# A change to a kernel

A Trainium2 kernel in Tile. Each change is traced through the code before it is run; then its result is given, and at the end why.

## The inputs

From the reference program:

~~~python
D_MODEL = 1024
BATCH = 1
SEQ = 512
DEPTH = 1
N_HEADS = 8
HEAD_DIM = 64
D_ATT = N_HEADS * HEAD_DIM
IDX_HEADS = 8
IDX_DIM = 32
TOPK_MAX = 256
Q_BLOCK = 128
D_RNN = 1024
RNN_BLOCKS = 16
RNN_BW = D_RNN // RNN_BLOCKS
CONV_W = 4
LRU_C = 8.0
D_FF = 2816
EPS = 1e-6
SPLITS = (D_ATT, HEAD_DIM, HEAD_DIM, IDX_HEADS * IDX_DIM, IDX_DIM, IDX_HEADS,
          D_RNN, D_RNN, D_MODEL, D_MODEL)
N_IN = sum(SPLITS)
kernel_name = "hybrid_dsa_rglru_macaron"
_drawn_inputs = setup_inputs
def setup_inputs(seed: int = 0) -> dict:
    key = jax.random.key(seed)
    ks = jax.random.split(key, 24)
    f32 = jnp.float32
    def w(k, shape, fan_in):
        return jax.random.normal(k, shape, f32) * (fan_in ** -0.5)
    def gain(k, shape):
        return 1.0 + 0.01 * jax.random.normal(k, shape, f32)
    u = jax.random.uniform(ks[13], (DEPTH, D_RNN), f32, minval=0.9, maxval=0.999)
    a0 = u ** (1.0 / LRU_C)
    lam = jnp.log(a0) - jnp.log1p(-a0)
    return {
        "x": jax.random.normal(ks[0], (BATCH, SEQ, D_MODEL), f32),
        "ffn1_norm": gain(ks[1], (DEPTH, D_MODEL)),
        "ffn1_wg": w(ks[2], (DEPTH, D_MODEL, D_FF), D_MODEL),
        "ffn1_wu": w(ks[3], (DEPTH, D_MODEL, D_FF), D_MODEL),
        "ffn1_wd": w(ks[4], (DEPTH, D_FF, D_MODEL), D_FF),
        "mix_norm": gain(ks[5], (DEPTH, D_MODEL)),
        "w_in": w(ks[6], (DEPTH, D_MODEL, N_IN), D_MODEL),
        "conv_w": w(ks[7], (DEPTH, CONV_W, D_RNN), CONV_W),
        "conv_b": 0.01 * jax.random.normal(ks[8], (DEPTH, D_RNN), f32),
        "rg_wa": w(ks[9], (DEPTH, RNN_BLOCKS, RNN_BW, RNN_BW), RNN_BW),
        "rg_ba": 0.01 * jax.random.normal(ks[10], (DEPTH, D_RNN), f32),
        "rg_wx": w(ks[11], (DEPTH, RNN_BLOCKS, RNN_BW, RNN_BW), RNN_BW),
        "rg_bx": 0.01 * jax.random.normal(ks[12], (DEPTH, D_RNN), f32),
        "rg_lam": lam,
        "w_att_proj": w(ks[14], (DEPTH, D_ATT, D_MODEL), D_ATT),
        "w_rnn_proj": w(ks[15], (DEPTH, D_RNN, D_MODEL), D_RNN),
        "w_out": w(ks[16], (DEPTH, D_MODEL, D_MODEL), D_MODEL),
        "ffn2_norm": gain(ks[17], (DEPTH, D_MODEL)),
        "ffn2_wg": w(ks[18], (DEPTH, D_MODEL, D_FF), D_MODEL),
        "ffn2_wu": w(ks[19], (DEPTH, D_MODEL, D_FF), D_MODEL),
        "ffn2_wd": w(ks[20], (DEPTH, D_FF, D_MODEL), D_FF),
        "final_norm": gain(ks[21], (D_MODEL,)),
    }
def setup_inputs(seed=0):
    import zlib
    import numpy as np
    out = dict(_drawn_inputs(seed))
    spreads = {}
    factors = {'ffn1_norm': 8.0,
     'mix_norm': 7.183,
     'conv_b': 12.101,
     'rg_ba': 64.0,
     'rg_bx': 64.0,
     'ffn2_norm': 55.463,
     'final_norm': 30.109}
    for name, (base, spread) in spreads.items():
        noise = np.random.default_rng([zlib.crc32(name.encode()), seed]).standard_normal(out[name].shape)
        drawn = base * np.exp(spread * noise) if base else spread * noise
        out[name] = __import__('jax').numpy.asarray(drawn.astype(out[name].dtype))
    for name, factor in factors.items():
        out[name] = (out[name] * factor).astype(out[name].dtype)
    return out
~~~

## The kernel

This version passes the check below. Parts that the changes do not touch are left out, as marked.

~~~python
from contextlib import ExitStack
import numpy as np
import concourse.bass as bass
import concourse.tile as tile
from concourse import mybir
from concourse._compat import with_exitstack
from concourse.masks import make_identity
F32 = mybir.dt.float32
F32R = mybir.dt.float32r
AF = mybir.ActivationFunctionType
ALU = mybir.AluOpType
P = 128
S = 512
D = 1024
KD = D // P
DFF = 2816
KF = DFF // P
NH = 8
HD = 64
TOPK = 128
QB = 128
NQ = S // QB
EPS = 1e-6
NEG = -3.0e38
TAKEN = -3.4e38
SPLIT = -3.2e38
ENGINES = {mybir.EngineType.PE, mybir.EngineType.DVE, mybir.EngineType.Activation, mybir.EngineType.Pool, mybir.EngineType.SP}
CHUNKS = ((0, 7), (7, 14), (14, 22))
EARLY, LATE, SLACK, HEADS = 0.3, 1.0, 0.0, 3
FD, FA = 1.08, 1.0
LEAD = 1
SLACKI = 2.5
GROUP = 4
AS = 3
HI, LO = 0.0, 2.0
SLOTS = 44
QLAG = 10.0
WARM = 8
GATES, SIDE = 1, (1, 2)
V_G1, V_GM, V_G2, V_GF = 0, 8, 16, 24
V_CW, V_CB, V_BA, V_BX, V_LAM = 32, 64, 72, 80, 88
NV = 96
class Plan:
    HOP = 0.15
    def __init__(self):
        self.clear()
    def clear(self):
        self.time = dict.fromkeys(("PE", "DVE", "ACT", "POOL", "SP", "DMA"), 0.0)
        self.ready, self.read, self.table = {}, {}, None
        self.live = {}
    def engine(self, which, engine):
        return Planned(self, which, engine)
    def add(self, which, cost, outs, ins):
        start = self.time[which]
        for i in ins:
            start = max(start, self.ready.get(i.name, -1.0) + self.HOP)
        for o in outs:
            start = max(start, self.ready.get(o.name, -1.0), self.read.get(o.name, -1.0))
        end = self.time[which] = start + cost
        for i in ins:
            self.read[i.name] = max(end, self.read.get(i.name, 0.0))
        for o in outs:
            self.ready[o.name] = end
    def copy(self, out, src):
        size = int(np.prod(out.shape)) * 4
        self.add("SP", 0.65, (), (src,))
        if out.shape[0] == P:
            for n in (self.ready, self.read):
                self.time["SP"] = max(self.time["SP"], n.get(out.name, 0.0))
        self.time["DMA"] = max(self.time["DMA"], self.time["SP"]) + size / 3.4e5
        self.ready[out.name] = self.read[src.name] = self.time["DMA"] + (2.0 if out.shape[0] == P else QLAG)
    def take(self, tag, tile):
        self.live.setdefault(tag, {})[tile.name] = False
        return tile
    def drop(self, *tiles):
        for held in self.live.values():
            for t in tiles:
                if t.name in held:
                    held[t.name] = True
    def free(self, tag, bufs):
        held, now = self.live.setdefault(tag, {}), self.time["PE"]
        for n in [n for n, dropped in held.items() if dropped and self.read.get(n, 0.0) + self.HOP < now]:
            del held[n]
        return bufs - len(held)
class Planned:
    TABLES = {"Exp": "exp", "Tanh": "exp", "Silu": "silu", "Sqrt": "sqrt", "Sigmoid": "sigmoid"}
    def __init__(self, plan, which, engine):
        self.plan, self.which, self.engine = plan, which, engine
    def cost(self, name, aps, args):
# ... lines 90 to 107 left out
    def dma_start(self, out, src):
        self.plan.copy(out, src)
        return self.engine.dma_start(out, src)
    def __getattr__(self, name):
        call = getattr(self.engine, name)
        def emit(*args, **kw):
            given = list(args) + list(kw.values())
            aps = [a for a in given if hasattr(a, "space")]
            outs = aps[:1] + ([kw["accum_out"]] if "accum_out" in kw else [])
            if name == "tensor_tensor_reduce":
                outs.append(args[-1])
            self.plan.add(self.which, self.cost(name, aps, given), outs, aps[1:])
            return call(*args, **kw)
        return emit
@with_exitstack
def hybrid_kernel(ctx, tc, xt, vec, w1u, w1d, wm, wki, wrg, watt, wrnn, wout, w2u, w2d, out):
    nc = tc.nc
    plan = Plan()
    V, A = plan.engine("DVE", nc.vector), plan.engine("ACT", nc.scalar)
    G, T = plan.engine("POOL", nc.gpsimd), plan.engine("PE", nc.tensor)
    Q = plan.engine("SP", nc.sync)
    const = ctx.enter_context(tc.tile_pool(name="const", bufs=1))
    resid = ctx.enter_context(tc.tile_pool(name="resid", bufs=1))
    yp = ctx.enter_context(tc.tile_pool(name="yp", bufs=16))
    big = ctx.enter_context(tc.tile_pool(name="big", bufs=SLOTS))
    ptp = ctx.enter_context(tc.tile_pool(name="ptp", bufs=1))
    raw = ctx.enter_context(tc.tile_pool(name="raw", bufs=3))
    wsp = ctx.enter_context(tc.tile_pool(name="wsp", bufs=3))
    tmp = ctx.enter_context(tc.tile_pool(name="tmp", bufs=4))
    patt = ctx.enter_context(tc.tile_pool(name="patt", bufs=3))
    small = ctx.enter_context(tc.tile_pool(name="small", bufs=4))
    psp = ctx.enter_context(tc.tile_pool(name="psp", bufs=4, space=bass.MemoryType.PSUM))
    f = lambda ap: ap.bitcast(F32)
    cnt = [0]
    def nm(s):
        cnt[0] += 1
        return f"{s}_{cnt[0]}"
    def slot(dt=F32, name="s"):
        return plan.take("slot", big.tile([P, S], dt, tag="slot", name=nm(name)))
    def work(name="t", cols=S):
        return tmp.tile([P, cols], F32, tag="tmp", name=nm(name))
    def awork(name="a"):
        return patt.tile([P, S], F32, tag="att", name=nm(name))
    def psum(tag="mm"):
        return psp.tile([P, S], F32, tag=tag, name=nm(tag))
    def psaux():
        return psum("aux")
    vt = const.tile([P, NV], F32, name="vt")
    x = [resid.tile([P, S], F32, name=f"x{k}") for k in range(KD)]
    ident = const.tile([P, P], F32, name="ident")
    mean = const.tile([P, P], F32, name="mean")
    epst = const.tile([P, 1], F32, name="epst")
    acc = resid.tile([P, S], F32, name="acc")
    rstd = resid.tile([P, S], F32, name="rstd")
    def col(base, k):
        return vt[:, base + k:base + k + 1]
    WMAX = KD * P
    pool_lo = [False]
    def wtiles(cols):
        r = raw.tile([P, WMAX], F32, tag="raw", name=nm("wr"))[:, :cols]
        h = wsp.tile([P, WMAX], F32R, tag="wh", name=nm("wh"))[:, :cols]
        l = wsp.tile([P, WMAX], F32R, tag="wl", name=nm("wl"))[:, :cols]
        return r, h, l
    def wsplit(r, h, l):
        n, t = h.shape[1] / 1e3, plan.time
        if not pool_lo[0] or t["ACT"] + n / 1.2 < t["DVE"] + n / 1.92 + HI:
            A.activation(h, r, AF.Copy)
        else:
            V.tensor_copy(h, r)
        if not pool_lo[0] or t["DVE"] + n / 0.96 + LO < t["POOL"] + n * 2.25:
            V.tensor_sub(l, r, f(h))
        else:
            G.tensor_sub(l, r, f(h))
    def wload(src, cols):
        r, h, l = wtiles(cols)
        Q.dma_start(r, src)
        wsplit(r, h, l)
        return h, l
    def mm3(ps, w, c, y, start, stop):
        h, l = w
        yh, yl = y
        T.matmul(ps, h[:, c], yh, start=start, stop=False)
        T.matmul(ps, h[:, c], yl, start=False, stop=False)
        T.matmul(ps, l[:, c], yh, start=False, stop=stop)
    def gemm(ps, w, ys, ks, first=True, last=True, m=P):
        n = len(ks)
        for i, k in enumerate(ks):
            mm3(ps, w, slice(i * m, (i + 1) * m), ys[k], first and i == 0, last and i == n - 1)
    def split(src, h, l):
        A.activation(h, src, AF.Copy)
        V.tensor_sub(l, src, f(h))
    def square(k, sq, E):
        if E is A:
            A.activation(sq, x[k], AF.Square)
        else:
            E.tensor_mul(sq, x[k], x[k])
    def norm_tile(k, g, E=A):
        if k == 0:
            square(k, acc, E)
        else:
            sq = work("sq")
            square(k, sq, E)
            V.tensor_add(acc, acc, sq)
        yh = yp.tile([P, S], F32R, tag="y", name=nm("yh"))
        yl = yp.tile([P, S], F32R, tag="y", name=nm("yl"))
        A.activation(yh, x[k], AF.Copy, scale=col(g, k))
        V.scalar_tensor_tensor(yl, x[k], col(g, k), f(yh), op0=ALU.mult, op1=ALU.subtract)
        return yh, yl
    def waits(which, *tiles, aux=0, att=0, slots=0, key=None):
        return which, tiles, aux, att, slots, key
    def norm_steps(*sums, blocks=range(NQ)):
        pc, n = psaux(), len(blocks)
        for i, a in enumerate(sums):
            if i:
                yield waits("PE", a)
            for j, b in enumerate(blocks):
                T.matmul(pc[:, j * QB:(j + 1) * QB], a[:, b * QB:(b + 1) * QB], mean, start=i + j == 0,
                         stop=i == len(sums) - 1 and j == n - 1)
        yield waits("ACT", pc)
        sd = small.tile([P, NQ], F32, tag="st", name=nm("sd"))[:, :n]
        A.activation(sd, pc.rearrange("p (b c) -> p b c", c=QB)[:, :n, 0], AF.Sqrt, bias=epst)
        yield waits("DVE", sd)
        rs = small.tile([P, NQ], F32, tag="m8", name=nm("rs"))[:, :n]
        V.reciprocal(rs, sd)
        yield waits("PE", rs)
        pb = psaux()[:, :n * QB]
        for j in range(n):
            T.transpose(pb[:, j * QB:(j + 1) * QB], rs[:, j:j + 1].to_broadcast([P, P]), ident)
        yield waits("ACT", pb)
        A.activation(rstd[:, blocks[0] * QB:(blocks[-1] + 1) * QB], pb, AF.Copy)
    def norm_rest(steps):
        for _ in steps:
            pass
    def ffn_act(pg, pu):
        tg, tu = work("tg"), work("tu")
        V.tensor_mul(tg, pg, rstd)
        A.activation(tg, tg, AF.Silu)
        V.tensor_mul(tu, pu, rstd)
        V.tensor_mul(tu, tu, tg)
        hh, hl = slot(F32R, "hh"), slot(F32R, "hl")
        split(tu, hh, hl)
        return hh, hl
    def ffn_up(y, wu, n0, hs):
        for n in range(n0, KF):
            tag = ("aux", "mm")[n % 2]
            pg, pu = psum(tag), psum(tag)
            gemm(pg, wload(wu[n, 0], KD * P), y, range(KD))
            if n == 0:
                norm = norm_steps(acc)
                for _ in range(3):
                    next(norm)
            gemm(pu, wload(wu[n, 1], KD * P), y, range(KD))
            if n == 0:
                norm_rest(norm)
            hs.append(ffn_act(pg, pu))
    def ffn_down(hs, wd, done, tiles=KD):
        for n in range(tiles):
            po = psum(("mm", "aux")[n % 2])
            for a, b in CHUNKS:
                w = wload(wd[n, :, a * P:b * P], (b - a) * P)
                gemm(po, w, hs, range(a, b), first=a == 0, last=b == KF)
            V.scalar_tensor_tensor(x[n], po, 0.5, x[n], op0=ALU.mult, op1=ALU.add)
            done(n)
# ... lines 271 to 276 left out
    WS = [wtiles(KD * P) for _ in range(3)]
    WP = [psum() for _ in range(3)]
# ... lines 279 to 281 left out
    warm = small.tile([P, 1], F32, tag="st", name="warm")
    A.activation(warm, epst, AF.Silu)
    CH = 2
# ... lines 285 to 300 left out
    norm = norm_steps(acc)
# ... lines 302 to 312 left out
    cc = const.tile([P, 8], F32, name="cc")
    lam = vt[:, V_LAM:V_LAM + 8]
    A.activation(z, lam, AF.Abs)
    A.activation(e, z, AF.Exp, scale=-1.0)
    V.tensor_scalar(z, e, 2.0, None, op0=ALU.add)
# ... lines 318 to 326 left out
    V.scalar_tensor_tensor(cc, cc, 2.0, z, op0=ALU.mult, op1=ALU.add)
    V.tensor_scalar(cc, cc, -8.0, None, op0=ALU.mult)
    hb = vt[:, V_BX:V_BX + 8]
    V.tensor_scalar(hb, hb, 0.5, None, op0=ALU.mult)
    rgw = {}
    def gate_weights(t):
        yield waits("PE", slots=2)
        r, w = slot(F32, "gr")[:, :2 * P], slot(F32R, "gw")
        h, l = w[:, :2 * P], w[:, 2 * P:3 * P]
        Q.dma_start(r, wrg[t])
        yield waits("ACT", r)
        A.activation(h, r, AF.Copy)
        for b in range(2):
            o, c = slice(b * 64, (b + 1) * 64), slice(b * P, (b + 1) * P)
            G.tensor_sub(l[o, :], r[o, c], f(h[o, c]))
        plan.drop(r)
        rgw[t] = h, l
    plan.clear()
    follow = []
    AM, ready = {}, set()
    def aux():
        return plan.take("aux", psaux())
    def att(name):
        return plan.take("att", awork(name))
    def due(item, slack=None):
        if item[0] is None:
            return True
        which, tiles, na, nt, ns, key = item[0]
        now = plan.time["PE"]
        if which == "SP":
            item[0] = None
            return False
        if key and key not in ready:
            return False
        if na > plan.free("aux", 4) or nt > plan.free("att", 3) or ns > plan.free("slot", SLOTS):
            return False
        if slack is not None and which != "PE" and plan.time[which] > now + slack * (1 + (which == "ACT") * AS):
            return False
        margin = EARLY if which != "PE" else -LATE
        return all(plan.ready.get(t.name, 0.0) + plan.HOP <= now + margin for t in tiles)
    def advance(items, item):
        try:
            item[0] = next(item[1])
            return True
        except StopIteration:
            items.remove(item)
            return False
    found = []
    def masks():
        first = slot(F32, "am")
        G.memset(first[:, :QB], 0.0)
        G.affine_select(out=first[:, :QB], in_=first[:, :QB], pattern=[[-1, QB]], base=0,
                        channel_multiplier=1, compare_op=ALU.is_ge, fill=-NEG)
        yield waits("PE", KI, key="KI")
        steps = [(qb, h) for qb in range(1, NQ) for h in range(8)]
        ams, pls, rls = {}, {}, {}
        for n in range(len(steps) + 4):
            if n >= 4:
# ... lines 385 to 389 left out
                if h == 0:
                    yield waits("DVE", rl, slots=1)
                    am = ams[qb] = slot(F32, "am")
                    V.tensor_scalar(am[:, :nk], rl[:, :nk], w, None, op0=ALU.mult)
# ... lines 394 to 404 left out
            if 2 <= n < len(steps) + 2:
                qb, h = steps[n - 2]
                nk = (qb + 1) * QB
                pl = pls.pop((qb, h))
                yield waits("ACT", pl, att=1)
                rl = rls[qb, h] = att("rl")
                A.activation(rl[:, :nk], pl[:, :nk], AF.Relu)
                plan.drop(pl)
            if n < len(steps):
                qb, h = steps[n]
                nk = (qb + 1) * QB
                yield waits("PE", QI[h], aux=1, key=h + 1)
                pl = pls[qb, h] = aux()
                T.matmul(pl[:, :nk], QI[h][:, qb * QB:(qb + 1) * QB], KI[:, :nk], start=True, stop=True)
# ... lines 419 to 421 left out
    def top_keys():
        for _ in range(1, NQ):
# ... lines 424 to 428 left out
            for r in range(TOPK // 8):
                m8 = small.tile([P, 8], F32, tag="m8", name=nm("m8"))
# ... lines 431 to 436 left out
    def head(qb, half, j, out, before):
        am = AM[qb]
        nk = (qb + 1) * QB
        nw = max(nk, 2 * QB)
        qs = slice(qb * QB, (qb + 1) * QB)
        h = half * 4 + j
        KH, KL = KV
        vvv = VV[0].rearrange("p (b c) -> p b c", c=P)
        yield waits("PE", QS[h], KL, aux=1)
        sc = aux()
        T.matmul(sc[:, :nw], QS[h][:, qs], KH[:, :nw], start=True, stop=False)
        T.matmul(sc[:, :nw], QS[h][:, qs], KL[:, :nw], start=False, stop=True)
        yield waits("DVE", sc, am, att=1)
        pm = att("pm")
        st = small.tile([P, 4], F32, tag="st", name=nm("st"))
# ... lines 452 to 464 left out
        V.tensor_scalar(pm[:, :nk], pm[:, :nk], st[:, 2:3], None, op0=ALU.mult)
        yield waits("PE", pm, aux=1)
        pt = aux()
        for b in range(qb + 1):
            T.transpose(pt[:, b * QB:(b + 1) * QB], pm[:, b * QB:(b + 1) * QB], ident)
        plan.drop(pm)
        yield waits("ACT", pt, key=before)
        if not out:
            out["n"] = 0
            for k in ("pth", "ptl"):
                out[k] = ptp.tile([P, NQ * S], F32R, tag=k, name=nm(k)).rearrange("p (b c) -> p b c", c=S)
# ... lines 476 to 483 left out
        if out["n"] < 4:
            return
        yield waits("PE", ptl, aux=1)
        po = aux()
        for b in range(qb + 1):
            T.matmul(po, vvv[:, b, :], pth[:, b, :], start=b == 0, stop=False)
            T.matmul(po, vvv[:, b, :], ptl[:, b, :], start=False, stop=b == qb)
        if qb == NQ - 1 and half:
            plan.drop(VV[0])
        yield waits("ACT", po, att=1)
        ready.add((qb, half))
        lo = att("lo")
# ... lines 496 to 505 left out
    def tick():
        for item in list(follow):
# ... lines 508 to 510 left out
        while moved:
# ... lines 512 to 518 left out
            for item in sorted(active, key=lambda i: -i[2]):
                if due(item, item[3]):
                    moved = advance(active, item) or moved
    def idle():
        plan.time["PE"] += 3 * S / 2.4e3
        idles.append(1)
        assert len(idles) < 500, [(i[0], i[1]) for i in follow + active]
        tick()
    idles = []
    jobs = []
    def dense(src, n, ys, then, m=P, before=None):
        jobs.append((src, n, ys, then, m) + ((before,) if before else ()))
    def run_jobs():
        raws, ws = [], []
        def fetch():
            if len(raws) < len(jobs):
                src, n, _, _, m = jobs[len(raws)][:5]
                t = wtiles(KD * P)
                Q.dma_start(t[0][:, :n * m], src)
                raws.append(t)
        def prepare():
            if len(ws) < len(jobs):
                n, m = jobs[len(ws)][1], jobs[len(ws)][4]
                r, h, l = raws[len(ws)]
                if m == P:
                    wsplit(r[:, :n * P], h[:, :n * P], l[:, :n * P])
                else:
                    v = lambda t, w: t[:, :n * w].rearrange("p (k c) -> p k c", c=w)
                    rv, hv = v(r, m), v(h, P)
                    A.activation(hv[:, :, 0:m], rv, AF.Copy)
                    A.activation(hv[:, :, m:64], rv[:, :, 0:64 - m], AF.Copy)
                    V.tensor_sub(hv[:, :, 64:64 + m], rv, f(hv[:, :, 0:m]))
                ws.append((h, l))
        for n in range(3):
            fetch()
        for n in range(2):
            prepare()
            fetch()
        for i, (src, n, ys, then, m, *starts) in enumerate(jobs):
            follow.extend([None, start()] for start in starts)
            ps = psum()
            for k in range(n):
                if m == P:
                    mm3(ps, ws[i], slice(k * P, (k + 1) * P), ys[k], k == 0, k == n - 1)
                else:
                    if k:
                        T.matmul(ps[:m, :], ws[i][0][:, k * P:k * P + m], ys[k][1], start=False, stop=False)
                    T.matmul(ps[:64 + m, :], ws[i][0][:, k * P:k * P + 64 + m], ys[k][0], start=k == 0, stop=k == n - 1)
                    if not k:
                        T.matmul(ps[:m, :], ws[i][0][:, k * P:k * P + m], ys[k][1], start=False, stop=False)
                if k == 1:
                    prepare()
                    fetch()
                if k == n - 1:
                    ws[i] = None
                    follow.append([waits("DVE", ps), then(ps)])
                tick()
        while follow:
            idle()
    wi = const.tile([P, NQ * 8], F32, name="wi")
    KI = slot(F32R, "KI")
    QI = []
    for k in ("pth", "ptl"):
        q = ptp.tile([P, NQ * S], F32R, tag=k, name=nm("QI"))
        QI.extend(q[:, j * S:(j + 1) * S] for j in range(4))
    KV, VV, QS = [], [], []
    gates, ATT, rnn, hrec, RN, SGR, SGA, M, MS, y2 = [], [], [], [], [], [], [], [], [], []
    def index_key(ps):
        yield waits("DVE", rstd)
        kw, kl = work("kw"), work("kl")
        V.tensor_mul(kl[:40, :], ps[64:104, :], rstd[64:104, :])
        V.tensor_mul(kw[:40, :], ps[:40, :], rstd[:40, :])
        V.tensor_add(kw[:40, :], kw[:40, :], kl[:40, :])
        yield waits("PE", kw, aux=1)
        pw = aux()
        for b in range(NQ):
            T.transpose(pw[:, b * 8:(b + 1) * 8], kw[32:40, b * QB:(b + 1) * QB], ident[32:40, 32:40])
        for g in range(2):
            A.activation(KI[32 * g:32 * g + 32, :], kw[0:32, :], AF.Copy)
        yield waits("DVE", KI, pw)
        for g in range(2, 4):
            V.tensor_sub(KI[32 * g:32 * g + 32, :], kw[0:32, :], f(KI[0:32, :]))
        V.tensor_scalar(wi, pw[:, :NQ * 8], 8 ** -0.5, 32 ** -0.5, op0=ALU.mult, op1=ALU.mult)
        ready.add("KI")
        plan.drop(pw)
    def index_query(t):
        def then(ps):
            if t == 0:
                yield from norm_steps(acc)
            yield waits("DVE", rstd)
            qf = work("qf")
            V.tensor_mul(qf, ps, rstd)
            yield waits("ACT", qf, slots=2)
            qh, ql = slot(F32R, "qih"), slot(F32R, "qil")
            A.activation(qh, qf, AF.Copy)
            yield waits("DVE", qh)
            V.tensor_sub(ql, qf, f(qh))
            for j in range(4):
                q = QI[4 * t + j]
                for g, src in enumerate((qh, ql, qh, ql)):
                    yield waits("PE", src)
                    Q.dma_start(f(q[32 * g:32 * g + 32, :]), f(src[32 * j:32 * j + 32, :]))
                    yield waits("SP")
                ready.add(4 * t + j + 1)
            plan.drop(qh, ql)
        return then
    def key_value(ps):
        kv = work("kv")
        V.tensor_mul(kv, ps, rstd)
        yield waits("PE", kv, aux=1, slots=3)
        KH, KL = slot(F32R, "KH"), slot(F32R, "KL")
        KV.extend((KH, KL))
        VV.append(slot(F32R, "VV"))
        pv = aux()
        for b in range(NQ):
            T.transpose(pv[:, b * 64:(b + 1) * 64], kv[64:128, b * QB:(b + 1) * QB], ident[64:128, 64:128])
        for o in (slice(0, 64), slice(64, 128)):
            A.activation(KH[o, :], kv[0:64, :], AF.Copy)
        yield waits("ACT", pv)
        vvv = VV[0].rearrange("p (b c) -> p b c", c=P)
        pvv = pv[:, :4 * 64].rearrange("p (b c) -> p b c", c=64)
        A.activation(vvv[:, :, 0:64], pvv, AF.Copy)
        for o in (slice(0, 64), slice(64, 128)):
            V.tensor_sub(KL[o, :], kv[0:64, :], f(KH[0:64, :]))
        yield waits("DVE", VV[0])
        V.tensor_sub(vvv[:, :, 64:128], pvv, f(vvv[:, :, 0:64]))
        plan.drop(pv)
    def query(t):
        def then(ps):
            qf = work("qf")
            V.scalar_tensor_tensor(qf, ps, -1.0, rstd, op0=ALU.mult, op1=ALU.mult)
            yield waits("ACT", qf, slots=2)
            QS.extend(slot(F32R, "QS") for _ in range(2))
            o = (slice(0, 64), slice(64, 128))
            for j in range(2):
                A.activation(QS[2 * t + j][o[j], :], qf[o[j], :], AF.Copy)
            yield waits("DVE", QS[2 * t + 1])
            for j in range(2):
                V.tensor_sub(QS[2 * t + j][o[1 - j], :], qf[o[j], :], f(QS[2 * t + j][o[j], :]))
            if t == 3:
                yield waits("DVE", slots=4)
                for _ in range(4):
                    ATT.append(slot(F32, "ATT"))
                ready.add("QS")
        return then
    def recurrent(t):
        o = slice(0, 64), slice(64, P)
        def then(ps):
            yield waits("DVE", ps, slots=1)
            xp = work("xp")
            V.tensor_mul(xp, ps, rstd)
            xc = slot(F32, "xc")
            V.tensor_scalar(xc, xp, col(V_CW + 24, t), col(V_CB, t), op0=ALU.mult, op1=ALU.add)
            yield waits("DVE", xc)
            for j in range(3):
                V.scalar_tensor_tensor(xc[:, 3 - j:], xp[:, :S - 3 + j], col(V_CW + 8 * j, t), xc[:, 3 - j:],
                                       op0=ALU.mult, op1=ALU.add)
            yield waits("ACT", xc, slots=2)
            xs = [slot(F32R, "xs") for _ in range(2)]
            for b in range(2):
                A.activation(xs[b][o[b], :], xc[o[b], :], AF.Copy)
            yield waits("DVE", xs[1])
            for b in range(2):
                V.tensor_sub(xs[b][o[1 - b], :], xc[o[b], :], f(xs[b][o[b], :]))
            while t not in rgw:
                yield waits("SP")
            yield waits("PE", xs[1], rgw[t][1])
            pgs = []
            h, l = rgw.pop(t)
            for b in range(2):
                pg = psum()
                T.matmul(pg, h[:, b * P:(b + 1) * P], xs[b], start=True, stop=False)
                T.matmul(pg, l[o[b], :], xs[b][o[b], :], start=False, stop=True)
                pgs.append(pg)
            plan.drop(h, *xs)
            yield waits("ACT", *pgs, slots=2)
            r, i = slot(F32, "r"), slot(F32, "i")
            for b in range(2):
                A.activation(i[o[b], :], pgs[b][o[1 - b], :], AF.Tanh, scale=0.5, bias=hb[o[1 - b], t:t + 1])
            fn = AF.Identity if t % GROUP < GROUP - 1 else AF.Sigmoid
            for b in range(2):
                A.activation(r[o[b], :], pgs[b][o[b], :], fn, bias=vt[o[b], V_BA + t:V_BA + t + 1])
            G.tensor_scalar(i, i, 0.5, 0.5, op0=ALU.mult, op1=ALU.add)
            G.tensor_mul(i, i, xc)
            gates.append((t, r, i, xc))
            if t % GROUP < GROUP - 1:
                return
# ... lines 706 to 708 left out
                A.activation(r, r, AF.Sigmoid)
            ths = []
            for t_, r, _, _ in group:
                yield waits("ACT", r, slots=1)
                c = cc[:, t_:t_ + 1]
                th = slot(F32, "th")
                A.activation(th, r, AF.Tanh, scale=c)
                A.activation(r, r, AF.Exp, scale=c)
                a2 = work("a2")
                A.activation(a2, r, AF.Square)
                yield waits("DVE", a2)
                V.scalar_tensor_tensor(th, a2, 1.0, th, op0=ALU.add, op1=ALU.mult)
                ths.append(th)
            yield waits("ACT", th)
            for th in ths:
                A.activation(th, th, AF.Sqrt, scale=-1.0)
            for th, (_, r, i, xc) in zip(ths, group):
                yield waits("DVE", i, th)
                V.tensor_mul(i, i, th)
                V.tensor_tensor_scan(xc, r, i, 0.0, ALU.mult, ALU.add)
                plan.drop(r, i, th)
                hrec.append(xc)
        return then
    GK = (2 / np.pi) ** 0.5
    def gelu_gate(t):
        def then(ps):
            yield waits("DVE", ps, slots=1)
            ge = slot(F32, "ge")
            V.tensor_mul(ge, ps, rstd)
            yield waits("ACT", ge)
            gu = work("gu")
            A.activation(gu, ge, AF.Square)
            yield waits("POOL", gu)
            G.tensor_scalar(gu, gu, 0.044715, 1.0, op0=ALU.mult, op1=ALU.add)
            G.tensor_mul(gu, gu, ge)
            yield waits("ACT", gu)
            A.activation(gu, gu, AF.Tanh, scale=GK)
            yield waits("DVE", gu)
            V.scalar_tensor_tensor(ge, gu, 1.0, ge, op0=ALU.add, op1=ALU.mult)
            while len(hrec) <= t:
                yield waits("SP")
            yield waits("DVE", hrec[t])
            V.scalar_tensor_tensor(ge, ge, 0.5, hrec[t], op0=ALU.mult, op1=ALU.mult)
            plan.drop(hrec[t])
            rnn.append(ge)
            if t < KD - 1:
                return
            for ge in rnn:
                yield waits("ACT", ge, slots=2)
                rh, rl = slot(F32R, "rh"), slot(F32R, "rl")
                A.activation(rh, ge, AF.Copy)
                yield waits("DVE", rh)
                V.tensor_sub(rl, ge, f(rh))
                plan.drop(ge)
                RN.append((rh, rl))
        return then
    def merge_gate(SG):
        def then(ps):
            yield from gate(ps, SG)
        return then
    def gate(ps, SG):
        yield waits("DVE", ps, slots=1)
        sg = slot(F32, "sg")
        SG.append(sg)
        V.tensor_mul(sg, ps, rstd)
        yield waits("ACT", sg)
        A.activation(sg, sg, AF.Tanh, scale=0.5)
    def merge_rnn(ps):
        m = SGR.pop(0)
        yield waits("DVE", m)
        V.scalar_tensor_tensor(m, m, 1.0, ps, op0=ALU.add, op1=ALU.mult)
        M.append(m)
        if len(M) == KD:
            for r in RN:
                plan.drop(*r)
    def merge_att(ps):
        sg = SGA.pop(0)
        yield waits("DVE", sg)
        V.scalar_tensor_tensor(sg, sg, 1.0, ps, op0=ALU.add, op1=ALU.mult)
        m = M.pop(0)
        V.tensor_add(sg, sg, m)
        plan.drop(m)
        yield waits("ACT", sg, slots=2)
        mh, ml = slot(F32R, "mh"), slot(F32R, "ml")
        A.activation(mh, sg, AF.Copy)
        yield waits("DVE", mh)
        V.tensor_sub(ml, sg, f(mh))
        plan.drop(sg)
        MS.append((mh, ml))
    def output(t):
        def then(ps):
            V.scalar_tensor_tensor(x[t], ps, 0.5, x[t], op0=ALU.mult, op1=ALU.add)
            yield waits("ACT", x[t])
            y2.append(norm_tile(t, V_G2))
        return then
    class Late:
        def __init__(self, got):
            self.got = got
        def __getitem__(self, k):
            while len(self.got()) <= k:
                idle()
            return self.got()[k]
    AT = []
    def split_attention():
        while active or todo:
            yield waits("SP")
        for at in ATT:
            yield waits("ACT", at, slots=2)
            h, l = slot(F32R, "ath"), slot(F32R, "atl")
            A.activation(h, at, AF.Copy)
            yield waits("DVE", h)
            V.tensor_sub(l, at, f(h))
            plan.drop(at)
            AT.append((h, l))
    def side():
        for t in range(GATES):
            yield wm[31 + t], KD, y, merge_gate(SGR)
        yield wm[4], KD, y, key_value
        for t in range(4):
            yield wm[t], KD, y, query(t)
        for t in range(GATES, KD):
            yield wm[31 + t], KD, y, merge_gate(SGR)
    pool_lo[0] = True
    rest = side()
    for t in range(2):
        dense(wm[5 + t], KD, y, index_query(t))
    dense(wki, KD, y, index_key, m=40)
    for t in range(KD + LEAD):
        if t < KD:
            jobs[-1] += (lambda t=t: gate_weights(t),)
            dense(wm[7 + t], KD, y, recurrent(t))
        if t >= LEAD:
            dense(wm[15 + t - LEAD], KD, y, gelu_gate(t - LEAD))
        if t % SIDE[1] < SIDE[0]:
            dense(*next(rest))
    for job in rest:
        dense(*job)
    for t in range(KD):
        dense(wrnn[t], KD, Late(lambda: RN), merge_rnn)
    for t in range(KD):
        dense(wm[23 + t], KD, y, merge_gate(SGA), before=split_attention if t == 1 else None)
    for t in range(KD):
        dense(watt[t], 4, Late(lambda: AT), merge_att)
    for t in range(KD):
        dense(wout[t], KD, Late(lambda: MS), output(t))
    with tc.manual_schedule(engines=ENGINES):
        run_jobs()
    pool_lo[0] = False
    hs = []
    ffn_up(y2, w2u, 0, hs)
    def done(n):
        sq = acc if n == 0 else work("sq")
        square(n, sq, A)
        if n:
            V.tensor_add(acc, acc, sq)
        if n % 3 == 2:
            G.tensor_scalar(x[n], x[n], col(V_GF, n), 0.0, op0=ALU.mult, op1=ALU.add)
# ... lines 866 to 871 left out
    V.scalar_tensor_tensor(e, po, 0.5, e, op0=ALU.mult, op1=ALU.add)
# ... lines 873 to 878 left out
        steps.append(norm_steps(acc, last, blocks=(2 * h, 2 * h + 1)))
        next(steps[h])
    pos = [psum()[:, :S // 2] for _ in halves]
    def products(h, i, j):
        for k in range(a + i, min(a + j, b)):
            mm3(pos[h], w, slice((k - a) * P, (k - a + 1) * P), [t[:, halves[h]] for t in hs[k]], k == a, k == b - 1)
    def squares(h):
        c = halves[h]
        V.scalar_tensor_tensor(e[:, c], pos[h], 0.5, e[:, c], op0=ALU.mult, op1=ALU.add)
        V.tensor_mul(last[:, c], e[:, c], e[:, c])
# ... lines 889 to 926 left out
def _tiles(w, kt, m=P):
    k, n = w.shape
    return w.reshape(kt, P, n // m, m).transpose(2, 1, 0, 3).reshape(n // m, P, kt * m)
def _cols(v):
    return v.reshape(-1, KD, P).transpose(2, 0, 1).reshape(P, -1)
# ... lines 932 to 947 left out
        "wm": _tiles(np.concatenate([w[:, :896], w[:, 936:]], axis=1), KD),
# ... lines 949 to 956 left out
def kernel(**inputs):
    import concourse.bacc as bacc
    from concourse.bass_utils import run_bass_kernel_spmd as run
    arrays = {k: np.ascontiguousarray(v) for k, v in _layout({k: np.asarray(v) for k, v in inputs.items()}).items()}
    nc = bacc.Bacc("TRN2", target_bir_lowering=False, num_devices=1)
    args = [nc.dram_tensor(k, v.shape, mybir.dt.from_np(v.dtype), kind="ExternalInput").ap() for k, v in arrays.items()]
    args.append(nc.dram_tensor("out", (KD, P, S), F32, kind="ExternalOutput").ap())
    with tile.TileContext(nc) as tc:
        hybrid_kernel(tc, *args)
    r = run(nc, [arrays], core_ids=[0])
    return np.ascontiguousarray(r.results[0]["out"].reshape(D, S).T)[None]
~~~

## The check

Each version is built for the chip and then run in the instruction-level simulator with its race detector on. The run must end, and the outputs must be finite and agree with the reference within bounds. A version can fail by a data race, a semaphore race, a deadlock, NaN or inf, wrong values, a read of memory that it has not written, or a refusal by the build. The simulator fills memory that was never written with NaN and refuses most reads of bytes that still belong to an earlier tile. Tile gives a tile its slot at its first write; tiles of one tag take their slots in the order in which the code first writes them, while other ready work may be reordered; a deadlock over slots is found when the kernel is built.

## Change 1, to the kernel above

~~~diff
--- before.py
+++ after.py
@@ -32,8 +32,7 @@
 SLACKI = 2.5
 GROUP = 4
 AS = 3
-HI, LO = 0.0, 2.0
-SLOTS = 44
+SLOTS = 60
 QLAG = 10.0
 WARM = 8
 GATES, SIDE = 1, (1, 2)
@@ -128,7 +127,6 @@
     Q = plan.engine("SP", nc.sync)
     const = ctx.enter_context(tc.tile_pool(name="const", bufs=1))
     resid = ctx.enter_context(tc.tile_pool(name="resid", bufs=1))
-    yp = ctx.enter_context(tc.tile_pool(name="yp", bufs=16))
     big = ctx.enter_context(tc.tile_pool(name="big", bufs=SLOTS))
     ptp = ctx.enter_context(tc.tile_pool(name="ptp", bufs=1))
     raw = ctx.enter_context(tc.tile_pool(name="raw", bufs=3))
@@ -162,22 +160,14 @@
     def col(base, k):
         return vt[:, base + k:base + k + 1]
     WMAX = KD * P
-    pool_lo = [False]
     def wtiles(cols):
         r = raw.tile([P, WMAX], F32, tag="raw", name=nm("wr"))[:, :cols]
         h = wsp.tile([P, WMAX], F32R, tag="wh", name=nm("wh"))[:, :cols]
         l = wsp.tile([P, WMAX], F32R, tag="wl", name=nm("wl"))[:, :cols]
         return r, h, l
     def wsplit(r, h, l):
-        n, t = h.shape[1] / 1e3, plan.time
-        if not pool_lo[0] or t["ACT"] + n / 1.2 < t["DVE"] + n / 1.92 + HI:
-            A.activation(h, r, AF.Copy)
-        else:
-            V.tensor_copy(h, r)
-        if not pool_lo[0] or t["DVE"] + n / 0.96 + LO < t["POOL"] + n * 2.25:
-            V.tensor_sub(l, r, f(h))
-        else:
-            G.tensor_sub(l, r, f(h))
+        A.activation(h, r, AF.Copy)
+        V.tensor_sub(l, r, f(h))
     def wload(src, cols):
         r, h, l = wtiles(cols)
         Q.dma_start(r, src)
@@ -208,13 +198,12 @@
             sq = work("sq")
             square(k, sq, E)
             V.tensor_add(acc, acc, sq)
-        yh = yp.tile([P, S], F32R, tag="y", name=nm("yh"))
-        yl = yp.tile([P, S], F32R, tag="y", name=nm("yl"))
+        yh, yl = slot(F32R, "yh"), slot(F32R, "yl")
         A.activation(yh, x[k], AF.Copy, scale=col(g, k))
         V.scalar_tensor_tensor(yl, x[k], col(g, k), f(yh), op0=ALU.mult, op1=ALU.subtract)
         return yh, yl
-    def waits(which, *tiles, aux=0, att=0, slots=0, key=None):
-        return which, tiles, aux, att, slots, key
+    def waits(which, *tiles, aux=0, att=0, slots=0, key=None, mm=0):
+        return which, tiles, aux, att, slots, key, mm
     def norm_steps(*sums, blocks=range(NQ)):
         pc, n = psaux(), len(blocks)
         for i, a in enumerate(sums):
@@ -336,29 +325,34 @@
         Q.dma_start(r, wrg[t])
         yield waits("ACT", r)
         A.activation(h, r, AF.Copy)
+        yield waits("DVE", h)
         for b in range(2):
             o, c = slice(b * 64, (b + 1) * 64), slice(b * P, (b + 1) * P)
-            G.tensor_sub(l[o, :], r[o, c], f(h[o, c]))
+            V.tensor_sub(l[o, :], r[o, c], f(h[o, c]))
         plan.drop(r)
         rgw[t] = h, l
     plan.clear()
+    for h, l in y:
+        plan.take("slot", h), plan.take("slot", l)
     follow = []
     AM, ready = {}, set()
     def aux():
         return plan.take("aux", psaux())
+    def main():
+        return plan.take("mm", psum())
     def att(name):
         return plan.take("att", awork(name))
     def due(item, slack=None):
         if item[0] is None:
             return True
-        which, tiles, na, nt, ns, key = item[0]
+        which, tiles, na, nt, ns, key, nm = item[0]
         now = plan.time["PE"]
         if which == "SP":
             item[0] = None
             return False
         if key and key not in ready:
             return False
-        if na > plan.free("aux", 4) or nt > plan.free("att", 3) or ns > plan.free("slot", SLOTS):
+        if nm > plan.free("mm", 4) or na > plan.free("aux", 4) or nt > plan.free("att", 3) or ns > plan.free("slot", SLOTS):
             return False
         if slack is not None and which != "PE" and plan.time[which] > now + slack * (1 + (which == "ACT") * AS):
             return False
@@ -556,7 +550,9 @@
             fetch()
         for i, (src, n, ys, then, m, *starts) in enumerate(jobs):
             follow.extend([None, start()] for start in starts)
-            ps = psum()
+            while plan.free("mm", 4) < 1:
+                idle()
+            ps = main()
             for k in range(n):
                 if m == P:
                     mm3(ps, ws[i], slice(k * P, (k + 1) * P), ys[k], k == 0, k == n - 1)
@@ -583,12 +579,16 @@
         QI.extend(q[:, j * S:(j + 1) * S] for j in range(4))
     KV, VV, QS = [], [], []
     gates, ATT, rnn, hrec, RN, SGR, SGA, M, MS, y2 = [], [], [], [], [], [], [], [], [], []
+    YN = []
     def index_key(ps):
-        yield waits("DVE", rstd)
+        for h, l in y:
+            plan.drop(h, l)
+        yield waits("DVE", rstd, key="norm")
         kw, kl = work("kw"), work("kl")
         V.tensor_mul(kl[:40, :], ps[64:104, :], rstd[64:104, :])
         V.tensor_mul(kw[:40, :], ps[:40, :], rstd[:40, :])
         V.tensor_add(kw[:40, :], kw[:40, :], kl[:40, :])
+        plan.drop(ps)
         yield waits("PE", kw, aux=1)
         pw = aux()
         for b in range(NQ):
@@ -605,9 +605,12 @@
         def then(ps):
             if t == 0:
                 yield from norm_steps(acc)
-            yield waits("DVE", rstd)
+                ready.add("norm")
+                follow.append([None, normalize()])
+            yield waits("DVE", rstd, key="norm")
             qf = work("qf")
             V.tensor_mul(qf, ps, rstd)
+            plan.drop(ps)
             yield waits("ACT", qf, slots=2)
             qh, ql = slot(F32R, "qih"), slot(F32R, "qil")
             A.activation(qh, qf, AF.Copy)
@@ -622,9 +625,22 @@
                 ready.add(4 * t + j + 1)
             plan.drop(qh, ql)
         return then
+    def normalize():
+        for k in range(KD):
+            yield waits("DVE", rstd)
+            t = work("yf")
+            V.scalar_tensor_tensor(t, x[k], col(V_GM, k), rstd, op0=ALU.mult, op1=ALU.mult)
+            yield waits("ACT", t, slots=2)
+            h, l = slot(F32R, "yh"), slot(F32R, "yl")
+            A.activation(h, t, AF.Copy)
+            yield waits("DVE", h)
+            V.tensor_sub(l, t, f(h))
+            YN.append((h, l))
     def key_value(ps):
+        yield waits("ACT", ps)
         kv = work("kv")
-        V.tensor_mul(kv, ps, rstd)
+        A.activation(kv, ps, AF.Copy)
+        plan.drop(ps)
         yield waits("PE", kv, aux=1, slots=3)
         KH, KL = slot(F32R, "KH"), slot(F32R, "KL")
         KV.extend((KH, KL))
@@ -645,16 +661,16 @@
         plan.drop(pv)
     def query(t):
         def then(ps):
-            qf = work("qf")
-            V.scalar_tensor_tensor(qf, ps, -1.0, rstd, op0=ALU.mult, op1=ALU.mult)
-            yield waits("ACT", qf, slots=2)
+            yield waits("ACT", ps, slots=2)
             QS.extend(slot(F32R, "QS") for _ in range(2))
             o = (slice(0, 64), slice(64, 128))
             for j in range(2):
-                A.activation(QS[2 * t + j][o[j], :], qf[o[j], :], AF.Copy)
+                A.activation(QS[2 * t + j][o[j], :], ps[o[j], :], AF.Copy, scale=-1.0)
             yield waits("DVE", QS[2 * t + 1])
             for j in range(2):
-                V.tensor_sub(QS[2 * t + j][o[1 - j], :], qf[o[j], :], f(QS[2 * t + j][o[j], :]))
+                V.scalar_tensor_tensor(QS[2 * t + j][o[1 - j], :], ps[o[j], :], -1.0, f(QS[2 * t + j][o[j], :]),
+                                       op0=ALU.mult, op1=ALU.subtract)
+            plan.drop(ps)
             if t == 3:
                 yield waits("DVE", slots=4)
                 for _ in range(4):
@@ -664,15 +680,14 @@
     def recurrent(t):
         o = slice(0, 64), slice(64, P)
         def then(ps):
-            yield waits("DVE", ps, slots=1)
-            xp = work("xp")
-            V.tensor_mul(xp, ps, rstd)
+            yield waits("ACT", ps, slots=1)
             xc = slot(F32, "xc")
-            V.tensor_scalar(xc, xp, col(V_CW + 24, t), col(V_CB, t), op0=ALU.mult, op1=ALU.add)
+            A.activation(xc, ps, AF.Identity, scale=col(V_CW + 24, t), bias=col(V_CB, t))
             yield waits("DVE", xc)
             for j in range(3):
-                V.scalar_tensor_tensor(xc[:, 3 - j:], xp[:, :S - 3 + j], col(V_CW + 8 * j, t), xc[:, 3 - j:],
+                V.scalar_tensor_tensor(xc[:, 3 - j:], ps[:, :S - 3 + j], col(V_CW + 8 * j, t), xc[:, 3 - j:],
                                        op0=ALU.mult, op1=ALU.add)
+            plan.drop(ps)
             yield waits("ACT", xc, slots=2)
             xs = [slot(F32R, "xs") for _ in range(2)]
             for b in range(2):
@@ -682,11 +697,11 @@
                 V.tensor_sub(xs[b][o[1 - b], :], xc[o[b], :], f(xs[b][o[b], :]))
             while t not in rgw:
                 yield waits("SP")
-            yield waits("PE", xs[1], rgw[t][1])
+            yield waits("PE", xs[1], rgw[t][1], mm=2)
             pgs = []
             h, l = rgw.pop(t)
             for b in range(2):
-                pg = psum()
+                pg = main()
                 T.matmul(pg, h[:, b * P:(b + 1) * P], xs[b], start=True, stop=False)
                 T.matmul(pg, l[o[b], :], xs[b][o[b], :], start=False, stop=True)
                 pgs.append(pg)
@@ -698,8 +713,9 @@
             fn = AF.Identity if t % GROUP < GROUP - 1 else AF.Sigmoid
             for b in range(2):
                 A.activation(r[o[b], :], pgs[b][o[b], :], fn, bias=vt[o[b], V_BA + t:V_BA + t + 1])
-            G.tensor_scalar(i, i, 0.5, 0.5, op0=ALU.mult, op1=ALU.add)
-            G.tensor_mul(i, i, xc)
+            plan.drop(*pgs)
+            yield waits("DVE", i)
+            V.scalar_tensor_tensor(i, i, 1.0, xc, op0=ALU.add, op1=ALU.mult)
             gates.append((t, r, i, xc))
             if t % GROUP < GROUP - 1:
                 return
@@ -724,25 +740,23 @@
                 A.activation(th, th, AF.Sqrt, scale=-1.0)
             for th, (_, r, i, xc) in zip(ths, group):
                 yield waits("DVE", i, th)
-                V.tensor_mul(i, i, th)
+                V.scalar_tensor_tensor(i, i, 0.5, th, op0=ALU.mult, op1=ALU.mult)
                 V.tensor_tensor_scan(xc, r, i, 0.0, ALU.mult, ALU.add)
                 plan.drop(r, i, th)
                 hrec.append(xc)
         return then
-    GK = (2 / np.pi) ** 0.5
+    GK, GC = (2 / np.pi) ** 0.5, 0.044715
     def gelu_gate(t):
         def then(ps):
-            yield waits("DVE", ps, slots=1)
-            ge = slot(F32, "ge")
-            V.tensor_mul(ge, ps, rstd)
-            yield waits("ACT", ge)
-            gu = work("gu")
-            A.activation(gu, ge, AF.Square)
-            yield waits("POOL", gu)
-            G.tensor_scalar(gu, gu, 0.044715, 1.0, op0=ALU.mult, op1=ALU.add)
-            G.tensor_mul(gu, gu, ge)
+            yield waits("ACT", ps, slots=1)
+            ge, gu = slot(F32, "ge"), work("gu")
+            A.activation(gu, ps, AF.Square)
+            A.activation(ge, ps, AF.Copy)
+            plan.drop(ps)
+            yield waits("DVE", ge)
+            V.scalar_tensor_tensor(gu, gu, 1 / GC, ge, op0=ALU.add, op1=ALU.mult)
             yield waits("ACT", gu)
-            A.activation(gu, gu, AF.Tanh, scale=GK)
+            A.activation(gu, gu, AF.Tanh, scale=GK * GC)
             yield waits("DVE", gu)
             V.scalar_tensor_tensor(ge, gu, 1.0, ge, op0=ALU.add, op1=ALU.mult)
             while len(hrec) <= t:
@@ -767,16 +781,19 @@
             yield from gate(ps, SG)
         return then
     def gate(ps, SG):
-        yield waits("DVE", ps, slots=1)
+        if SG is SGA and len(SG) == KD - 1:
+            for h, l in YN:
+                plan.drop(h, l)
+        yield waits("ACT", ps, slots=1)
         sg = slot(F32, "sg")
         SG.append(sg)
-        V.tensor_mul(sg, ps, rstd)
-        yield waits("ACT", sg)
-        A.activation(sg, sg, AF.Tanh, scale=0.5)
+        A.activation(sg, ps, AF.Tanh, scale=0.5)
+        plan.drop(ps)
     def merge_rnn(ps):
         m = SGR.pop(0)
         yield waits("DVE", m)
         V.scalar_tensor_tensor(m, m, 1.0, ps, op0=ALU.add, op1=ALU.mult)
+        plan.drop(ps)
         M.append(m)
         if len(M) == KD:
             for r in RN:
@@ -785,6 +802,7 @@
         sg = SGA.pop(0)
         yield waits("DVE", sg)
         V.scalar_tensor_tensor(sg, sg, 1.0, ps, op0=ALU.add, op1=ALU.mult)
+        plan.drop(ps)
         m = M.pop(0)
         V.tensor_add(sg, sg, m)
         plan.drop(m)
@@ -798,7 +816,8 @@
     def output(t):
         def then(ps):
             V.scalar_tensor_tensor(x[t], ps, 0.5, x[t], op0=ALU.mult, op1=ALU.add)
-            yield waits("ACT", x[t])
+            plan.drop(ps)
+            yield waits("ACT", x[t], slots=2)
             y2.append(norm_tile(t, V_G2))
         return then
     class Late:
@@ -820,15 +839,15 @@
             V.tensor_sub(l, at, f(h))
             plan.drop(at)
             AT.append((h, l))
+    yn = Late(lambda: YN)
     def side():
         for t in range(GATES):
-            yield wm[31 + t], KD, y, merge_gate(SGR)
-        yield wm[4], KD, y, key_value
+            yield wm[31 + t], KD, yn, merge_gate(SGR)
+        yield wm[4], KD, yn, key_value
         for t in range(4):
-            yield wm[t], KD, y, query(t)
+            yield wm[t], KD, yn, query(t)
         for t in range(GATES, KD):
-            yield wm[31 + t], KD, y, merge_gate(SGR)
-    pool_lo[0] = True
+            yield wm[31 + t], KD, yn, merge_gate(SGR)
     rest = side()
     for t in range(2):
         dense(wm[5 + t], KD, y, index_query(t))
@@ -836,9 +855,9 @@
     for t in range(KD + LEAD):
         if t < KD:
             jobs[-1] += (lambda t=t: gate_weights(t),)
-            dense(wm[7 + t], KD, y, recurrent(t))
+            dense(wm[7 + t], KD, yn, recurrent(t))
         if t >= LEAD:
-            dense(wm[15 + t - LEAD], KD, y, gelu_gate(t - LEAD))
+            dense(wm[15 + t - LEAD], KD, yn, gelu_gate(t - LEAD))
         if t % SIDE[1] < SIDE[0]:
             dense(*next(rest))
     for job in rest:
@@ -846,14 +865,13 @@
     for t in range(KD):
         dense(wrnn[t], KD, Late(lambda: RN), merge_rnn)
     for t in range(KD):
-        dense(wm[23 + t], KD, y, merge_gate(SGA), before=split_attention if t == 1 else None)
+        dense(wm[23 + t], KD, yn, merge_gate(SGA), before=split_attention if t == 1 else None)
     for t in range(KD):
         dense(watt[t], 4, Late(lambda: AT), merge_att)
     for t in range(KD):
         dense(wout[t], KD, Late(lambda: MS), output(t))
     with tc.manual_schedule(engines=ENGINES):
         run_jobs()
-    pool_lo[0] = False
     hs = []
     ffn_up(y2, w2u, 0, hs)
     def done(n):
~~~

### Trace

1. Hunks in order.
   - Constants: `HI, LO` go; `SLOTS` goes from 44 to 60.
   - Pool `yp` (16 tiles) goes.
   - `wsplit` always uses ACT, then DVE.
   - `norm_tile` takes yh and yl from tag `slot`; `waits` gains `mm`.
   - `gate_weights` subtracts on DVE after `waits("DVE", h)`.
   - After `plan.clear()`, y is entered in the plan; `main()` counts tag `mm`; `due` tests it; `run_jobs` idles for a bank.
   - `index_key` drops y and waits for key "norm". `index_query(0)` adds that key and starts `normalize`, which fills `YN`.
   - `key_value`, `query`, `recurrent`, `gelu_gate` and `gate` read `ps` without rstd and drop it.
   - The gate and gelu algebra is refactored. `gate` drops YN at the eighth SGA. The merges drop `ps`; `output` waits for two slots. Jobs on `wm` from `wm[7]` on use `yn`.

2. SBUF space. Formerly 44 slots plus 16 yp tiles made 60 tiles of 512 x 4 = 2048 bytes; now there are 60 slots of 2048 bytes. Growth is zero.

3. Does one tag suffice where two served? In FFN1, y holds 16 slots and `hs` holds 22 x 2 = 44, so 60. During `ffn_down` the old y has had its last gemm, so its 16 slots serve the new y while `hs` stays. In FFN2, y2 holds 16 and `hs` 44, again 60; every other tile of the mixer has its last reader emitted before `ffn_up`. The fit is exact, and the waits point to earlier work. Lines 866 to 871 and 873 to 878 are left out; whatever they take comes when y2 is no longer read.

4. Removed names. The printed uses of `pool_lo`, `HI`, `LO` and `yp` all go with the hunks. In `due`, `nm` becomes a local that hides the naming function; `due` makes no tile, so nothing calls it. Every printed waiter comes from `waits`, which now returns seven fields. The unpacking fits.

5. Is the projection arithmetic kept? `normalize` forms x * gain * rstd and splits it, so the projections arrive already scaled. `key_value` copies; `query` negates through `scale=-1.0`, and its low part is (ps * -1) - high. The jobs with `y` are the two `index_query` jobs and `index_key`, and these still multiply by rstd. No projection is scaled twice or left unscaled.

6. Recurrent algebra. Identity with scale `V_CW + 24` and bias `V_CB` equals the former mult and add. The three taps read `ps[:, :S - 3 + j]`. Then i = (tanh + 1) * xc, later times 0.5 and th, which equals the former (0.5 tanh + 0.5) * xc * th. The gelu: (g² + 1/GC) * g with scale GK * GC equals GK * (g + GC g³). Merge gate: tanh(0.5 ps), as before. Values agree.

7. Operand rules. The new VectorE instructions with `ps` have one PSUM tensor and one SBUF tensor. The Trainium skill's PSUM page allows one PSUM tensor input and says that a second reads as zeros; none has two. In `query` both inputs start at `o[j]`. In `gate_weights` r and h share partitions `o`, so their quadrants agree. GpSimd gets no PSUM operand. ScalarE may read PSUM. Legal.

8. First reads of YN. Job 3 evaluates `ys[k]` through `Late`, which idles until `YN` has entry k, and each entry is appended after both of its writes are emitted. For rstd: key "norm" is added only after `norm_steps` has emitted its rstd copy, so the FFN1 rstd cannot be taken. x is changed only in `output`, far later. Each byte has a writer.

9. Could `tmp` with four buffers deadlock in the manual order? Five tiles matter: qf of jobs 0 and 1, kw, kl, and yf. kl ends inside one step, at `V.tensor_add(kw[:40, :], ...)`. If index_key runs before normalize, yf takes the slot of kl: qf, qf, kw, yf make four. The bad order would be qf, qf, yf all unread when kl and kw are written.
   With 0.64 us per `mm3` (the figure `idle` uses), job 1 takes about 5.1 us and job 2, with 16 matmuls, about 3.4. The norm chain starts when job 0 ends and needs roughly 5.5 us (Sqrt, reciprocal, the one-microsecond `LATE` margin, transposes, copy), ending near the end of job 1. Then qf of job 0 is finished long before index_key, and qf of job 1 about 2 us after its start, inside job 2. `cost` is left out, so this is an estimate; at index_key about one foreign tile, yf, stays. normalize holds one yf at a time.

10. Later tmp users. xp and the qf of `query` are gone; kv, gu, a2 and the sq that `output` takes through `norm_tile` stay, fewer than before. gu is released at the `ge` update, before the wait for `hrec`. This is easier than before.

11. Can the `mm` count stop? Job 0 takes ps0, job 1 ps1, job 2 ps2, job 3 ps3: four of four. Job 3 then waits for `YN`, which needs rstd from `aux` tiles and no `mm`. The three earlier tiles are dropped once rstd is due. A middle trip: `recurrent` drops `ps` after the taps, before asking `mm=2`, and drops both `pgs` after their last reads. While a job holds one bank, three remain, so `mm=2` can be met when the rest drain. Every `then` shows a drop: index_query, index_key, key_value, query, recurrent, gelu, gate, both merges, output. The count returns to zero at the last job.

12. Slot counts in the mixer. y (16) is dropped at the start of index_key, after the last matmul that reads it. YN (16) then stays where yp's 16 stood, leaving the old 44. At the last SGA gate `len(SG) == KD - 1` must hold before that gate appends. Gate 6 appends as soon as `ps` is due and one slot is free; gate 7 begins a job later, about 5 us. YN has no reader after that gemm. y2 then takes 16, as yp did. The condition holds unless slots starve just there.

13. Gate order. `gates.append` now comes after `waits("DVE", i)`. Could recurrent(3) group before recurrent(2) has appended? Item 2 stands earlier in `follow`, and its i is written earlier on ACT, so it becomes due no later. Lines 706 to 708 and the body of `tick` are left out; no printed line reverses the order.

14. DVE and ACT queues. `gate_weights` now waits for h before its VectorE reads, and Tile orders the accesses. The `idles` limit is 500; the new wait for normalize is about 8 x 2.5 us / 0.64, some 30 ticks, which leaves room if the former count was moderate.

15. Weighing. No certain fault was found. The riskiest new access is the write of kw beside the yf tiles in `tmp`; it is closed by the `V.tensor_add` that ends kl and by the early end of the norm chain. Next are the exact fit of 60 slots and the drop at `len(SG) == KD - 1`. The forecast is that the version passes, with a deadlock over slots as the main alternative.

Verdict before the run: it passes the check (chance of passing: 77 in 100).

### Result

The version deadlocked.

~~~text
DeadlockException: Deadlock detected!
Tile kw_437_2725 (needed by I-2728, InstTensorTensor from kernel.py::119) is waiting for a slot of tag 'tmp' of pool 'tmp' (bufs=4); all of that tag's slots are held by kl_438_2726, qf_434_2707, qf_435_2709, yf_436_2713.
If the tiles on a line above must be live at the same time, raise bufs= for their tag or give some of them another tag.
  line 982, in kernel: with tile.TileContext(nc) as tc:
~~~

## Trying a fix

The message says that kw_437 finds all four `tmp` slots held by kl_438, qf_434, qf_435 and yf_436. The counters 434 to 438 are consecutive, so `nm` named no `qih` between them: the added key "norm" released both queries, `normalize` and `index_key` close together. Each `qf` and `yf` still needs its `tensor_sub` on VectorE, emitted after the write of kw. `kl` is written first and is read only by the `tensor_add` behind that write. So VectorE waits on itself. Step 9 described this order and dismissed it on estimated times. A repair has to take kw and kl out of `tmp`. A fifth `tmp` buffer would add 2 KiB to a nearly full SBUF, while `slot` has room once `y` is dropped, so both tiles go there, counted and dropped.

~~~diff
--- before.py
+++ after.py
@@ -584,10 +584,10 @@
         for h, l in y:
             plan.drop(h, l)
-        yield waits("DVE", rstd, key="norm")
-        kw, kl = work("kw"), work("kl")
+        yield waits("DVE", rstd, slots=2, key="norm")
+        kw, kl = slot(F32, "kw"), slot(F32, "kl")
         V.tensor_mul(kl[:40, :], ps[64:104, :], rstd[64:104, :])
         V.tensor_mul(kw[:40, :], ps[:40, :], rstd[:40, :])
         V.tensor_add(kw[:40, :], kw[:40, :], kl[:40, :])
-        plan.drop(ps)
+        plan.drop(ps, kl)
         yield waits("PE", kw, aux=1)
         pw = aux()
@@ -601,5 +601,5 @@
         V.tensor_scalar(wi, pw[:, :NQ * 8], 8 ** -0.5, 32 ** -0.5, op0=ALU.mult, op1=ALU.mult)
         ready.add("KI")
-        plan.drop(pw)
+        plan.drop(pw, kw)
     def index_query(t):
         def then(ps):
~~~

Two `qf` and one `yf` now fill at most three of the four `tmp` slots, and each next `yf` follows the emitted readers of the one before. The two extra `slot` tiles come when `y` is dropped, far below 60, and SBUF does not grow. The remaining risk is a later deadlock or race that this one hid, in the exact fit of 60 slots or in left-out lines. Chance of passing: 77 in 100.

The patched version passed the check.

The run confirms that moving `kw` and `kl` to `slot` ends the deadlock and that no other fault stops the check; the patched version was not run on a chip. The patch cures the fault, at the price that `index_key` also waits for two counted slots. "The added key "norm" released both queries, `normalize`" is false of `normalize`: `follow.append` starts it and it waits for `rstd`. "A repair has to take kw and kl out of `tmp`" is too strict: with `yf` alone taken out, two `qf`, `kw` and `kl` would again make four. `tmp` itself stays uncounted, for `kv`, `gu` and `a2` too.

## Why change 1 failed

The deciding rule: as the check's text says, a tile takes its slot at its first write; when no slot of its tag is free, that write must wait until an earlier tile of the tag has had its last reader. In a manual order that reader may not stand behind the waiting write on the same engine. So the `tmp` tiles whose last readers stand behind a waiting write on the same engine must fit `bufs=4` together with the tile that it writes. Before the change there was no `yf`: two `qf`, `kw` and `kl` made exactly four.

On a chip. The build stops while the instructions are being ordered, so no program exists and nothing reaches a chip.

The trace in hindsight. Step 9 went wrong. It named the failing set itself, "qf, qf, yf all unread when kl and kw are written", then dismissed it with "The norm chain starts when job 0 ends" and an estimate of microseconds while `cost` is left out. An estimate is no guard. The printed code shows that nothing counts `tmp`: `work` calls `tmp.tile` without `plan.take`, and `due` has no test for it. The users of `tmp` that meet here also hang on one event, the end of `norm_steps`, through key "norm", `rstd` or the `follow.append` beside it, so after it they can come due close together.

Step 15 repeats the error by calling the case closed by "the early end of the norm chain". In step 9, that `kl` ends inside one step did not help, since `kl` and `kw` must first be held together. The patched version needs no estimate here: without `kw` and `kl`, this group holds at most three `tmp` tiles.

To carry over. When a change adds a user of a small shared tag in a manually ordered schedule, count every tile of that tag that can be live at once against `bufs`, and accept only a bound that the code itself enforces, never a timing estimate.
